# A change to a kernel

A Trainium2 kernel in raw Bass. Each change is traced through the code before it is run; then its result is given, and at the end why.

## The inputs

From the reference program:

~~~python
D_MODEL = 1024
BATCH = 1
SEQ = 256
DEPTH = 2
GRID_W = 64
CTX_LEN = 256
D_MIX = 1024
HEAD_DIM = 64
EPS = 1e-6
A_GROUPS = 4
A_WIDTH = A_GROUPS * HEAD_DIM
CHUNK = 128
B_HEADS = 8
B_KV_HEADS = 2
B_GROUP = B_HEADS // B_KV_HEADS
B_WIDTH = B_HEADS * HEAD_DIM
B_KV_WIDTH = B_KV_HEADS * HEAD_DIM
Q_BLOCK = 128
ATTN_SCALE = HEAD_DIM ** -0.5
ROPE_THETA = 10000.0
HALF_ROT = HEAD_DIM // 2
ROPE_FREQS = HALF_ROT // 2
C_HEADS = 4
C_WIDTH = C_HEADS * HEAD_DIM
M_CHUNK = 128
F_BIAS_LO = 3.0
F_BIAS_HI = 6.0
SPLIT_SIZES = (A_WIDTH, A_WIDTH, A_WIDTH,
               B_WIDTH, B_KV_WIDTH, B_KV_WIDTH, B_WIDTH,
               C_WIDTH, C_WIDTH, C_WIDTH, C_WIDTH, C_WIDTH, 4 * C_HEADS)
D_IN = 3 * A_WIDTH + 2 * B_WIDTH + 2 * B_KV_WIDTH + 5 * C_WIDTH + 4 * C_HEADS
N_MIXERS = 4
N_HEADS = D_MODEL // HEAD_DIM
RMS_EPS = 1e-6
NEG_INF = -1e30
ATTN_QBLOCK = 128
MOBA_BLOCK = 256
MOBA_TOPK = 3
MOBA_QCHUNK = 32
MLA_HEADS = N_HEADS
MLA_Q_LORA = 3 * D_MODEL // 8
def setup_inputs(seed=0):
    out = dict(first_inputs(seed))
    for name, value in second_inputs(seed + 1).items():
        if name != "x":
            out[name + "_2"] = value
    return out
def setup_inputs(seed=0):
    import zlib
    import numpy as np
    out = dict(_drawn_inputs(seed))
    spreads = {}
    factors = {'b_ada': 4.994,
     'g_norm': 6.622,
     'b_s': 8.0,
     'g_q': 8.0,
     'g_k': 8.0,
     'g_head': 8.0,
     'norm_mix_2': 5.507,
     'norm_final_2': 2.846,
     'b_q_norm_2': 8.0,
     'b_kv_norm_2': 8.0,
     'ffn_conv_b_2': 3.706}
    for name, (base, spread) in spreads.items():
        noise = np.random.default_rng([zlib.crc32(name.encode()), seed]).standard_normal(out[name].shape)
        drawn = base * np.exp(spread * noise) if base else spread * noise
        out[name] = jnp.asarray(drawn.astype(out[name].dtype))
    for name, factor in factors.items():
        out[name] = (out[name] * factor).astype(out[name].dtype)
    return out
~~~

## The kernel

This version passes the check below. Parts that the changes do not touch are left out, as marked.

~~~python
from contextlib import ExitStack
import numpy as np
import concourse.bass as bass
from concourse import mybir
F32 = mybir.dt.float32
F32R = mybir.dt.float32r
ALU = mybir.AluOpType
ACT = mybir.ActivationFunctionType
AXX = mybir.AxisListType.X
P = 128
D = 1024
KD = D // P
SEQ, CTX = 256, 256
# ... lines 14 to 112 left out
class Signals:
    def __init__(self, nc, ctx, known):
        self.nc, self.ctx, self.known = nc, ctx, known
        self.sems, self.value, self.reached, self.raiser = {}, {}, {}, {}
        self.seen, self.alias = {}, {}
# ... lines 118 to 122 left out
    def raises(self, key, by=1):
        sem = self.sem(key[0])
        self.value[key[0]] += by
        assert key not in self.reached, key
        self.reached[key] = self.value[key[0]]
        return sem, by
    def when(self, key):
        return self.sem(key[0]), 1 if self.known is None else self.known[key]
    def due(self, eng, *keys):
        points = []
        for key in keys:
            while not isinstance(key, list) and key in self.alias:
                key = self.alias[key]
            if isinstance(key, list):
                points += self.due(eng, *key)
            elif key is not None:
                sem, value = self.when(key)
# ... lines 140 to 144 left out
class Use:
    def __init__(self, mem, name, n, fill, free, before):
        self.mem, self.empty = mem, before
        kind = name.rstrip("0123456789")
        self.full = (f"{kind}_filled_by_{fill}", name, n)
        self.read = {who: (f"{kind}_read_by_{who}", name, n) for who in free}
        self.freed = list(self.read.values())
class Buffer:
    def __init__(self, name, mem):
        self.name, self.mem, self.n, self.before = name, mem, 0, []
    def take(self, fill, free):
        u = Use(self.mem, self.name, self.n, fill, free, self.before)
        self.n += 1
        self.before = u.freed
        return u
class Ring:
    def __init__(self, name, mems):
        self.buffers, self.n = [Buffer(f"{name}{i}", m) for i, m in enumerate(mems)], 0
    def take(self, fill, free=("dve",)):
        self.n += 1
        return self.buffers[(self.n - 1) % len(self.buffers)].take(fill, free)
    def last_reads(self):
        return [k for b in self.buffers for k in b.before]
class Stage:
    def __init__(self, name):
        self.name = name
        self.pe = self.act = self.dve = self.pool = None
class Piece:
    pass
def program(nc, known, stream, vecs, con, x_in, gate_w, gate_b, b_s, w_s, out):
    with ExitStack() as ctx:
        sg = Signals(nc, ctx, known)
        raises, when, due, alias = sg.raises, sg.when, sg.due, sg.alias
        kdup_read, gm_mixed = [None], {}
        def sb(name, shape, dt=F32):
            return ctx.enter_context(nc.sbuf_tensor(name, shape, dt))
# ... lines 181 to 192 left out
        AV = sb("AV", [P, TT, 4, HD])
# ... lines 194 to 201 left out
        MOD = sb("MOD", [P, 2, 24, 2])
# ... lines 203 to 211 left out
        CUM = sb("CUM", [P, 2, 2, TT, C_HEADS])
# ... lines 213 to 222 left out
        def con_(name):
            return C[:, CON[name][0]:CON[name][1]]
# ... lines 225 to 232 left out
        def factor(i):
            return flat(KDUP[:])[:, SEQ * i:SEQ * (i + 1)]
# ... lines 235 to 246 left out
        ABANK = ring_of(banks[4:8])
# ... lines 248 to 259 left out
        def take(n, split=True, at=None):
# ... lines 261 to 318 left out
        def tick(who):
            return raises((f"{who}_step", sg.value.get(f"{who}_step", 0) + 1))
        def ticked(who):
            return sg.sem(f"{who}_step"), sg.value[f"{who}_step"]
# ... lines 323 to 326 left out
        LN_EXP = "natural_log_exp_and_others"
        class AdaPair:
            def __init__(self, l, i, cs, room):
                self.l, self.i, self.cs, self.room = l, i, cs, room
                for c in cs:
                    c.used = ("ada_chunk_used", c.i)
            def take(self, ring, copied_by="dve"):
                self.row, self.turned = ring.take("pe", (copied_by,)), ring.take("pe", ("dve",))
# ... lines 335 to 355 left out
            def add_bias(self, e):
# ... lines 357 to 359 left out
                if i < 4:
                    bias = vec("b_ada", 24 * l, 24).rearrange("p (h j) -> p h j", h=3)[:, 0:2, 2 * i:2 * i + 2]
                    made = MOD[:, l].rearrange("p (h j) v -> p h j v", h=3)[:, 0:2, 2 * i:2 * i + 2, :]
                    x = u.mem[:, 0:8].rearrange("p (h j v) -> p h j v", h=2, v=2)
                    bias = bias.unsqueeze(3).broadcast_to([P, 2, 2, 2])
                else:
                    at = 16 + 4 * (i - 4)
                    made, x = MOD[:, l, at:at + 4], u.mem[:, 0:8].rearrange("p (j v) -> p j v", v=2)
                    bias = spread(vec("b_ada", 24 * l + at, 4), 4, 2)
                nc.vector.tensor_tensor(made, x, bias, ALU.add).then_inc(*raises(u.read["dve"]))
# ... lines 370 to 376 left out
            def made(self):
                return [("gain_made", self.l, self.i)] if self.i < 4 else self.turned.freed
        class AdaBeside:
            def __init__(self, pairs, ring, after):
                self.pairs, self.ring, self.steps = pairs, ring, 2 * len(pairs) + 1
                self.after = after
# ... lines 383 to 403 left out
        def start(pairs):
# ... lines 405 to 502 left out
            def dve(e):
# ... lines 504 to 510 left out
                for l in range(2):
                    g = vec("g_qk", 2 * l)
                    nc.vector.tensor_scalar(g, g, HD ** -0.5, None, ALU.mult).then_inc(*tick("dve"))
                    e.wait_ge(*ticked("dve"))
# ... lines 515 to 542 left out
        def norm(name, src, nk, n, width, ready, gain, shift=None, dst=0, op_free=None, in_place=False,
# ... lines 544 to 580 left out
            def pe(e):
                for point in due(e, tot.empty, ("ones_set",)):
                    e.wait_ge(*point)
                for k in range(nk):
                    for point in due(e, sq[k].full):
                        e.wait_ge(*point)
                    nc.tensor.matmul(tot.mem[:, 0:n], ONES[:], sq[k].mem[:, 0:n], start=(k == 0),
                                          stop=(k == nk - 1)).then_inc(*raises(sq[k].read["pe"] if k < nk - 1 else ("norm_sum", name)))
# ... lines 589 to 596 left out
            def dve(e):
# ... lines 598 to 601 left out
                for k in range(nk + 2):
# ... lines 603 to 609 left out
                    for v, q in parts:
# ... lines 611 to 614 left out
                        if in_place:
                            ins.then_inc(*raises(ri.read["dve"] if (last and k == nk - 1) else ("normed", name, k, v)))
# ... lines 617 to 621 left out
            def act(e):
                act_sum(e)
                if not in_place:
                    act_operand(e)
# ... lines 626 to 633 left out
        class SquareSum:
            def __init__(self, name, src, nk, reader=("act",)):
                self.name, self.src, self.nk = name, src, nk
                self.sq = [tile.take("act", ("pe",)) for _ in range(nk)]
                self.tot = ABANK.take("pe", reader)
                self.full = ("square_sum", name)
                self.sq[-1].freed[:] = [self.full]
            def square(self, e, k):
                for point in due(e, self.sq[k].empty):
                    e.wait_ge(*point)
                nc.scalar.activation(self.sq[k].mem[:, 0:SEQ], self.src(k), ACT.Square).then_inc(*raises(self.sq[k].full))
            def add(self, e, ks):
                for k in ks:
# ... lines 647 to 651 left out
                    nc.tensor.matmul(self.tot.mem[:, 0:SEQ], ONES[:], self.sq[k].mem[:, 0:SEQ], start=(k == 0),
                                     stop=(k == self.nk - 1)).then_inc(
                        *raises(self.sq[k].read["pe"] if k < self.nk - 1 else self.full))
# ... lines 655 to 658 left out
            nc.scalar.activation(out, src, ACT.Ln, bias=bias,
                                 scale=1.0 if scale is None else scale).then_inc(*raises(read))
            for point in due(e, read):
                e.wait_ge(*point)
            nc.scalar.activation(out, out, ACT.Exp, scale=-0.5).then_inc(*raises(("factor_made", name)))
# ... lines 664 to 683 stand in the diff
                                                   OPH[:, dst + k, lo:lo + SEQ].bitcast(F32), ALU.mult,
                                                   ALU.subtract).then_inc(*raises(("scaled_lo_made", name, k)))
            s.act, s.dve = act, dve
            s.block = lambda k: [("scaled_hi_made", name, k), ("scaled_lo_made", name, k)]
            s.done = [("scaled_hi_made", name, nk - 1), ("scaled_lo_made", name, nk - 1)]
            return s
        def turn_factor(name, u, src, e, ready):
            for point in due(e, u.empty, ready):
                e.wait_ge(*point)
            for b in range(SEQ // P):
                mm = nc.tensor.transpose(u.mem[:, P * b:P * (b + 1)], src[:, P * b:P * (b + 1)], ident)
            mm.then_inc(*raises(u.full))
        def take_columns(name, u, at, e):
            for point in due(e, u.full):
                e.wait_ge(*point)
            n = SEQ // P
            nc.vector.tensor_copy(FCOL[:, at:at + n],
                                  u.mem[:, 0:SEQ].rearrange("p (a b) -> p a b", b=P)[:, :, 0]).then_inc(*raises(u.read["dve"]))
        class SplitOperand:
            def __init__(self, name, blocks, n, ready, op_free):
                self.name, self.blocks, self.n, self.ready, self.op_free = name, blocks, n, ready, op_free
            def act(self, e, k):
                for point in due(e, self.op_free, self.ready[k]):
                    e.wait_ge(*point)
                nc.scalar.activation(OPH[:, k, 0:self.n], self.blocks[k], ACT.Copy).then_inc(
                    *raises(("y_hi_made", self.name, k)))
            def dve(self, e, k):
                for point in due(e, self.op_free, self.ready[k], ("y_hi_made", self.name, k)):
                    e.wait_ge(*point)
                nc.vector.tensor_tensor(OPL[:, k, 0:self.n], self.blocks[k], OPH[:, k, 0:self.n].bitcast(F32),
                                        ALU.subtract).then_inc(*raises(("y_lo_made", self.name, k)))
            def block(self, k):
                return [("y_hi_made", self.name, k), ("y_lo_made", self.name, k)]
        class Job:
            def __init__(self, parts, who, evict, turn=None):
                self.parts, self.who, self.evict, self.turn = parts, who, evict, turn
                self.after_first = None
                self.ring = self.op_block = None
# ... lines 722 to 780 left out
            def act(e):
                split_ahead(e, "act", first.s + 2)
                for j in jobs[s.begun:]:
                    empty_bank(e, "act", j)
            def dve(e):
                split_ahead(e, "dve", first.s + 2)
                for j in jobs[s.begun:]:
                    empty_bank(e, "dve", j)
# ... lines 789 to 892 left out
                def act(e):
                    for point in due(e, u.full):
                        e.wait_ge(*point)
                    nc.scalar.activation(VB[:], u.mem[:].rearrange("p (t n) -> p t n", n=P), ACT.Copy).then_inc(
                        *raises(u.read["act"]))
# ... lines 898 to 909 left out
                def dve(e):
                    for point in due(e, u.full, ("gate_b_loaded",)):
                        e.wait_ge(*point)
                    nc.vector.tensor_tensor(GATE[:], u.mem[:, 0:64].rearrange("p (t n) -> p t n", n=16),
                                            GB[:, l, :].unsqueeze(1).broadcast_to([P, TT, 16]),
                                            ALU.add).then_inc(*raises(u.read["dve"]))
# ... lines 916 to 927 left out
        class HeadNorms:
            def __init__(self, l, pr, last_scored):
                self.l, self.last_scored, self.ring = l, last_scored, BESIDE
                n = T if l == 0 else SEQ
                self.blocks = {"k": (KB, T, vec("g_qk", 2 * l + 1), pr.keys)}
                for b in range(4):
                    self.blocks[b] = (QB + b, n, vec("g_qk", 2 * l), pr.q[b])
                self.t, self.tot, self.k_ready, self.q_ready = {}, {}, [], {}
            def square(self, b):
                l, (at, m, g, ready), st = self.l, self.blocks[b], stage(f"qk{self.l}_square")
                t = self.t[b] = small.take("act", ("dve",))
                def act(e):
                    for point in due(e, ready, t.empty):
                        e.wait_ge(*point)
                    nc.scalar.activation(t.mem[:, 0:m], proj(at)[:, 0, 0:m], ACT.Square).then_inc(*raises(t.full))
                st.act = act
            def scale(self, b):
                l, (at, m, g, ready), st = self.l, self.blocks[b], stage(f"qk{self.l}_scale")
                t, tot = self.t[b], self.ring.take("pe", ("act",))
                def pe(e):
                    for point in due(e, t.full, tot.empty, ("constants_loaded",)):
                        e.wait_ge(*point)
                    nc.tensor.matmul(tot.mem[:, 0:m], con_("blk"), t.mem[:, 0:m], start=True, stop=True).then_inc(
# ... lines 951 to 961 left out
                def dve(e):
                    for point in due(e, ("head_factor", l, b)):
                        e.wait_ge(*point)
                    x = proj(at)[:, 0, 0:m]
                    nc.vector.scalar_tensor_tensor(x, x, g, t.mem[:, 0:m], ALU.mult, ALU.mult).then_inc(
                        *raises(("head_scaled", l, b)))
                st.pe, st.act, st.dve = pe, act, dve
            def rotate_keys(self):
# ... lines 970 to 973 left out
                def pe(e):
                    kn = proj(KB)[:, 0, :]
                    for kv in range(2):
# ... lines 977 to 981 left out
                        nc.tensor.matmul(plain[kv].mem[:], con_("dup")[:, half], kn, start=True, stop=True).then_inc(
                            *raises(plain[kv].full))
                def dve(e):
                    for kv in range(2):
# ... lines 986 to 988 left out
                        nc.vector.tensor_tensor(tv, turned[kv].mem[:, 0:SEQ], con_("sin1"), ALU.mult).then_inc(
# ... lines 990 to 992 left out
                        nc.vector.tensor_copy(KDUP[:, kv, SEQ:T], plain[kv].mem[:, SEQ:T]).then_inc(*tick("dve"))
# ... lines 994 to 1000 left out
            def rotate(self, b):
# ... lines 1002 to 1005 left out
                def pe(e):
                    for point in due(e, ("head_scaled", l, b), turned.empty):
                        e.wait_ge(*point)
                    nc.tensor.matmul(turned.mem[:, 0:SEQ], con_("rot16"), x, start=True, stop=True).then_inc(
                        *raises(turned.full))
                def dve(e):
                    for point in due(e, turned.full):
                        e.wait_ge(*point)
                    nc.vector.tensor_tensor(t.mem[:, 0:SEQ], turned.mem[:, 0:SEQ], con_("sin1"), ALU.mult).then_inc(
                        *raises(turned.read["dve"]))
                    nc.vector.tensor_tensor(x, x, con_("cos1"), ALU.mult).then_inc(*tick("dve"))
                    for point in due(e, turned.freed):
                        e.wait_ge(*point)
                    e.wait_ge(*ticked("dve"))
                    nc.vector.tensor_tensor(x, x, t.mem[:, 0:SEQ], ALU.add).then_inc(*raises(t.read["dve"]))
                st.pe, st.dve = pe, dve
        class CausalPairs:
            def __init__(self, name, parts, v, ready, v_ready, turned_by, masked_by, lo):
                self.name, self.parts, self.v, self.ready, self.v_ready = name, parts, v, ready, v_ready
                self.turned_by, self.masked_by, self.lo = turned_by, masked_by, lo
                self.S, self.E, self.T, self.O, self.full = {}, {}, {}, {}, {}
                self.twin = twin[1]
# ... lines 1028 to 1083 left out
            def dve_step(self, e, what, p):
                if what == "max":
# ... lines 1086 to 1089 left out
                    if self.masked_by == "dve":
                        nc.vector.tensor_tensor(own, own, low, ALU.add).then_inc(*tick("dve"))
                        e.wait_ge(*ticked("dve"))
# ... lines 1093 to 1142 left out
        class HeadPairs:
            def __init__(self, name, blocks, ready, lag, scores):
                self.name, self.blocks, self.ready, self.lag = name, blocks, ready, lag
                self.rings = scores
                self.n = len(blocks)
                self.steps, self.units = self.n + lag + 3, self.n
                self.S, self.E, self.T, self.O, self.full = [], [], [], [], []
# ... lines 1150 to 1285 left out
        class Gmlp:
            def __init__(self, l, pr, ws_key):
                self.l, self.pr, self.ws_key = l, pr, ws_key
                self.ring = BESIDE if l == 0 else OPAIR
                self.ntt = TT if l == 0 else SEQ // P
                self.nh, self.n = self.ntt // 2, self.ntt * P
                self.mean, self.var = RS[:, 0, 0:4 * self.ntt], RS[:, 1, 0:4 * self.ntt]
                self.groups = AV[:, 0:self.ntt].rearrange("p t g d -> p (t g) d")
# ... lines 1294 to 1304 left out
                def pool(e):
                    for point in due(e, self.pr.ready("au", "az")):
                        e.wait_ge(*point)
                    for j in range(2):
                        u, z = proj(AU + j)[:, 0, 0:self.n], proj(AZ + j)[:, 0, 0:self.n]
                        nc.gpsimd.tensor_tensor(u, u, z, ALU.mult).then_inc(*raises(("u_gated", l, j)))
                st.dve, st.pool = dve, pool
            def square(self):
                st, l = stage(f"gmlp{self.l}_square"), self.l
                self.sq = [large.take("act", ("dve",)) for _ in range(self.nh)]
                def act(e):
                    e.wait_ge(*when(("v_centred", l)))
                    for i in range(self.nh):
                        for point in due(e, self.sq[i].empty):
                            e.wait_ge(*point)
                        nc.scalar.activation(self.sq[i].mem[:].rearrange("p (t g d) -> p t g d", t=2, d=HD),
                                             AV[:, 2 * i:2 * i + 2], ACT.Square).then_inc(*raises(self.sq[i].full))
# ... lines 1322 to 1339 left out
                def dve(e):
                    e.wait_ge(*when(("v_rstd", l)))
                    nc.vector.tensor_tensor(self.groups, self.groups, spread(self.var, ng, HD), ALU.mult).then_inc(
                        *raises(("v_normed", l)))
# ... lines 1344 to 1379 left out
        class Recurrent:
            def __init__(self, l, pr):
                self.l, self.pr = l, pr
                self.ntt = TT if l == 0 else SEQ // P
                self.units = {}
            def gates(self):
                return GATE[:].rearrange("p t (d g h) -> p d g t h", d=2, g=2)
            def log_forget(self):
                st, l, gates = stage(f"gate{self.l}_log"), self.l, self.gates()
                def dve(e):
                    for point in due(e, self.pr.gates):
                        e.wait_ge(*point)
                    for d in range(2):
                        nc.vector.tensor_copy(LF[:, 3, d], gates[:, d, 1]).then_inc(*tick("dve"))
                    e.wait_ge(*ticked("dve"))
                    nc.vector.scalar_tensor_tensor(LF[:, 0], LF[:, 3], -1.0, LF[:, 3], ALU.mult, ALU.min).then_inc(
                        *raises(("forget_abs", l)))
                    nc.vector.tensor_scalar(LF[:, 3], LF[:, 3], 0.0, None, ALU.min).then_inc(*tick("dve"))
                    e.wait_ge(*ticked("dve"))
# ... lines 1399 to 1432 left out
            def cumulate(self):
# ... lines 1434 to 1447 left out
                def dve(e):
                    for point in due(e, self.R.empty):
                        e.wait_ge(*point)
                    nc.vector.memset(R[:, 0:2 * P], 0.0).then_inc(*tick("dve"))
# ... lines 1452 to 1460 left out
                    e.wait_ge(*ticked("dve"))
# ... lines 1462 to 1465 left out
            def running_maxima(self):
# ... lines 1467 to 1473 left out
                def dve(e):
                    for point in due(e, wt.full):
                        e.wait_ge(*point)
                    for rows, step in ((slice(32, 48), 1), (slice(96, 112), -1)):
                        x = wt.mem[rows, 0:P][:, ::step]
                        nc.vector.tensor_tensor_scan(self.CM[rows, :][:, ::step], x, ONES[rows, :], -3e38, ALU.max,
                                                     ALU.mult).then_inc(*tick("dve"))
                    nc.vector.tensor_scalar(self.S1, wt.mem[:, 0:P], con_("row_gate"), con_("row_one"), ALU.mult,
                                            ALU.add).then_inc(*raises(wt.read["dve"]))
                    e.wait_ge(*ticked("dve"))
# ... lines 1484 to 1489 left out
                    nc.vector.tensor_tensor(self.L.mem[:].rearrange("p (t s) -> p t s", s=P),
                                            self.S1.unsqueeze(1).broadcast_to([P, TT, P]),
                                            spread(con_("chunk_of"), TT, P), ALU.mult).then_inc(*raises(self.L.full))
                st.pe, st.dve = pe, dve
            def carry_maxima(self):
# ... lines 1495 to 1500 left out
                total = CUM[:, 1].rearrange("p d t h -> p (d t) h")
# ... lines 1502 to 1509 left out
                def dve(e):
                    nc.vector.memset(self.W.rearrange("p (d k c) -> p d k c", d=2, k=2)[:, :, 0, 0:16],
                                     1.0).then_inc(*tick("dve"))
                    nc.vector.memset(blocks[:, at[0], :], 0.0).then_inc(*tick("dve"))
# ... lines 1514 to 1516 left out
                    for i in range(4):
                        e.wait_ge(*ticked("dve"))
                        nc.vector.tensor_tensor(top[:, by[i], :], blocks[:, at[i], :], seen[:, by[i], :],
                                                ALU.max).then_inc(*(raises(gb.read["dve"]) if i == 3 else tick("dve")))
                        if i < 3:
                            e.wait_ge(*ticked("dve"))
# ... lines 1523 to 1530 left out
                    nc.vector.tensor_tensor(two(DW[:, 0]), before, two(MTOP[:]), ALU.subtract).then_inc(*tick("dve"))
                    nc.vector.tensor_tensor(DW[:, 1], GI[:], MTOP[:], ALU.subtract).then_inc(*raises(("decay_args", l)))
                def act(e):
                    nc.scalar.preload_act_table_set(LN_EXP)
                    e.wait_ge(*when(("decay_args", l)))
                    nc.scalar.activation(DW[:], DW[:], ACT.Exp).then_inc(*raises(("decays", l)))
                st.pe, st.dve, st.act = pe, dve, act
            def row_maxima(self):
# ... lines 1539 to 1546 left out
                def dve(e):
# ... lines 1548 to 1556 left out
                    nc.vector.tensor_tensor(self.Z.mem[:].rearrange("p (h t) -> p h t", t=P),
                                            self.S2.unsqueeze(1).broadcast_to([P, 4, P]),
                                            spread(con_("head_of"), 4, P), ALU.mult).then_inc(*raises(self.Z.full))
                st.pe, st.dve = pe, dve
            def token_maxima(self):
# ... lines 1562 to 1571 left out
                def dve(e):
                    for point in due(e, nb.full):
                        e.wait_ge(*point)
                    x = nb.mem[:, 0:32].rearrange("p (d c) -> p d c", d=2)
                    nc.vector.tensor_tensor(two(IG[:, 1]), x, two(CUM[:, 0]), ALU.subtract).then_inc(*tick("dve"))
                    nc.vector.tensor_tensor(two(IG[:, 0]), x, self.before, ALU.add).then_inc(*raises(nb.read["dve"]))
                def act(e):
                    nc.scalar.preload_act_table_set(LN_EXP)
                    for point in due(e, nb.freed):
                        e.wait_ge(*point)
                    nc.scalar.activation(IG[:], IG[:], ACT.Exp).then_inc(*raises(("inter_weights", l)))
# ... lines 1583 to 1633 left out
            def begin(self, tt):
# ... lines 1635 to 1666 left out
                def dve(e):
                    for d, mask in ((0, "up"), (1, "low")):
                        for point in due(e, u.D[d].full, u.e[d].empty, ("constants_loaded",)):
                            e.wait_ge(*point)
                        nc.vector.tensor_tensor(u.e[d].mem[:].rearrange("p (h t) -> p h t", t=P),
                                                u.D[d].mem[:].rearrange("p (h t) -> p h t", t=P),
                                                con_(mask).unsqueeze(1).broadcast_to([P, 4, P]), ALU.add).then_inc(
# ... lines 1674 to 1694 left out
            def finish(self, tt):
                st, l, u = stage(f"chunk{self.l}_finish"), self.l, self.units[tt]
                A = [banks[2 + r].take("pe", ("dve",)) for r in range(2)]
# ... lines 1698 to 1717 left out
                def dve(e):
                    for point in due(e, u.I[1].full, ("inter_weights", l)):
                        e.wait_ge(*point)
                    for r in range(2):
                        nc.vector.tensor_tensor(DEN[:, r], v(u.I[r])[:, :, HD].rearrange("p (d j) -> p d j", j=2),
                                                weight(0, r), ALU.mult).then_inc(*tick("dve"))
# ... lines 1724 to 1732 left out
                    for r in range(2):
                        nc.vector.tensor_tensor(DEN[:, r], DEN[:, r],
                                                v(A[r])[:, :, HD].rearrange("p (d j) -> p d j", j=2),
                                                ALU.add).then_inc(*tick("dve"))
# ... lines 1737 to 1741 left out
                    for r in range(2):
                        nc.vector.scalar_tensor_tensor(RD[:, r], DEN[:, r], -1.0, weight(1, r), ALU.mult,
                                                       ALU.max).then_inc(*tick("dve"))
                    e.wait_ge(*ticked("dve"))
                    nc.vector.tensor_tensor(RD[:], RD[:], DEN[:], ALU.max).then_inc(*tick("dve"))
                    e.wait_ge(*ticked("dve"))
                    nc.vector.reciprocal(RD[:], RD[:]).then_inc(*tick("dve"))
                    e.wait_ge(*ticked("dve"))
                    nc.vector.tensor_tensor(X8, X8, spread(RD[:].rearrange("p r d j -> p (r d j)"), 8, HD),
                                            ALU.mult).then_inc(*tick("dve"))
                    e.wait_ge(*ticked("dve"))
# ... lines 1753 to 1756 left out
        class RecurrentOut:
            def __init__(self, l, pr, last):
                self.l, self.pr, self.last = l, pr, last
                self.ring = BESIDE if l == 0 else ring_of(banks[4:6])
                self.ntt = TT if l == 0 else SEQ // P
                self.n, self.ng = self.ntt * P, 2 * self.ntt
                self.r = LF[:, 0].rearrange("p d t h -> p (d t h)")[:, 0:2 * self.ng]
                self.h = [proj(CQ + j)[:, 0, 0:self.n] for j in range(2)]
            def square(self):
# ... lines 1766 to 1793 left out
                def dve(e):
                    e.wait_ge(*when(("h_rstd", l)))
                    for j in range(2):
                        x = self.h[j].rearrange("p (g d) -> p g d", d=HD)
                        nc.vector.tensor_tensor(x, x, spread(self.r[:, ng * j:ng * (j + 1)], ng, HD),
                                                ALU.mult).then_inc(*raises(("h_normed", l, j)))
# ... lines 1800 to 1825 left out
                def pool(e):
                    for point in due(e, self.pr.ready("cz", "co")):
                        e.wait_ge(*point)
                    for j in range(2):
                        z, o = proj(CZ + j)[:, 0, 0:n], proj(CO + j)[:, 0, 0:n]
                        nc.gpsimd.tensor_tensor(z, z, o, ALU.mult).then_inc(*raises(("c_gates", l, j)))
# ... lines 1832 to 1861 left out
        class Parts:
            def __init__(self, product):
                self.product = product
            def take_step(self, n):
                pass
            def pe_step(self, e, n):
                i, ks = n
                if ks is not None:
                    self.product.fill_part(e, self.product.jobs[i], ks)
            def step(self, e, who, n):
                i, ks = n
                if ks is None:
                    self.product.empty_bank(e, who, self.product.jobs[i])
            def pool_step(self, e, n):
                pass
        class Jobs:
            def __init__(self, product, apart=False):
                self.product, self.apart = product, apart
            def take_step(self, n):
                pass
# ... lines 1882 to 1891 left out
            def pool_step(self, e, n):
                pass
        def in_turn(s, plan, first):
            for what, n in plan:
                what.take_step(n)
            def pe(e):
# ... lines 1898 to 1904 stand in the diff
            def dve(e):
                first.split_first(e, "dve")
                for what, n in plan:
                    what.step(e, "dve", n)
            def pool(e):
                for what, n in plan:
                    what.pool_step(e, n)
# ... lines 1912 to 1939 left out
        def rotate(name, n_groups, group, nb, lhsT, cos, sin, ready, tables_ready=None):
# ... lines 1941 to 1983 left out
        def ffn(l, ready, op_free, lo, hidden):
            total = SquareSum(f"ffn{l}", x_block, KD)
            operand = scaled_operand(f"ffn{l}", x_block, KD, lambda k: vec("norm_ffn", KD * l + k), ready, op_free,
# ... lines 1987 to 2157 left out
        def mla_k(factor_ready):
            c, = take(1)
            jobs = []
            for a in range(0, 8, 2):
                parts = [(c, lambda m, j=j: m[:, j * SEQ:(j + 1) * SEQ], 2,
                          lambda k, b=a + j: (cols(c, k, b * P, P, 1024), op(3 + k, 0, SEQ))) for j in range(2)]
                def evict(e, u, a=a):
                    for point in due(e, factor_ready):
                        e.wait_ge(*point)
                    rr = factor(2).unsqueeze(1).broadcast_to([P, 2, SEQ])
# ... lines 2168 to 2180 left out
                            e.wait_ge(*point)
                        nc.scalar.activation(V3[:, tt, 512 * half:512 * half + 512], u.mem[:], ACT.Copy,
                                             scale=FCOL[:, 2 + tt:3 + tt]).then_inc(*raises(u.read["act"]))
                    jobs.append(Job(parts, "act", evict_v))
            return jobs
# ... lines 2186 to 2192 stand in the diff
                    e.wait_ge(*point)
                nc.tensor.matmul(bank.mem[:, 0:SEQ], con_("rot16"), kr, start=True, stop=True).then_inc(
                    *raises(bank.full))
            def dve(e):
                for point in due(e, bank.full, t.empty):
# ... lines 2198 to 2212 stand in the diff
        pairs = []
        area = [[PROJ[:, i * CHUNK:(i + 1) * CHUNK]] for i in range(5)]
        for i, at in enumerate(((None, area[0]), (area[1], area[2]), (area[3], area[4]), (None, None))):
            scale = take(1, False, at=at[0])
            shift = take(1, False, at=at[1])
# ... lines 2218 to 2221 left out
        for l in range(2):
# ... lines 2223 to 2375 left out
            for j in range(at.steps):
# ... lines 2377 to 2381 left out
                if l == 0 and j < mod.steps:
# ... lines 2383 to 2393 left out
            wo = w_out_product(l, wo_chunks, sp.block, gate_made[l].made())
            x_ready = wo.block
            op_free = wo.used
        def x_block(k):
            return X[:, k, 0:SEQ]
        def plain_norm(name, gains, k0, ready, op_free, in_place=False):
            return norm(name, x_block, KD, SEQ, D, ready, lambda v, k: vec(gains, k0 + k), op_free=op_free,
# ... lines 2401 to 2408 stand in the diff
                if n in self.pes:
                    self.pes[n](e)
            def step(self, e, who, n):
                todo = self.acts if who == "act" else self.dves
# ... lines 2413 to 2419 stand in the diff
                operand.act(e)
                nc.scalar.preload_act_table_set(LN_EXP)
                split_hi(e, operand.ahead)
                rest_act(e)
            def dve(e):
                operand.dve(e)
                split_lo(e, operand.ahead)
                rest_dve(e)
            s.act, s.dve, s.pe = act, dve, lambda e: total.add(e, range(6))
# ... lines 2429 to 2433 left out
        def first_final_act(e):
            inverse_root(e, "first_final", factor(0), sum1.tot.mem[:, 0:SEQ], 1.0 / D, sum1.full, sum1.tot.read["act"])
            for k in range(KD):
                for point in due(e, ("x_normed", k)):
                    e.wait_ge(*point)
                sum2.square(e, k)
# ... lines 2440 to 2454 left out
        def mix0_dve(e):
            for point in due(e, ("factor_made", "norm_mix0"), ("factor_made", "first_final")):
                e.wait_ge(*point)
            nc.vector.tensor_tensor(factor(1), factor(1), factor(0), ALU.mult).then_inc(*raises(("mix0_factor",)))
            e.wait_ge(*when(("mix0_factor",)))
            nc.vector.tensor_tensor(factor(2), con_("cos2"), factor(1), ALU.mult).then_inc(*raises(("moba_cos",)))
            nc.vector.tensor_tensor(factor(3), con_("sin2"), factor(1), ALU.mult).then_inc(*raises(("moba_sin",)))
# ... lines 2462 to 2474 left out
        F, A, V_ = (lambda name, what=what: [(qkv_jobs, (what, qkv.at[name]))] for what in ("fill", "act", "dve"))
        Ra, Rb = (lambda i, what=what: [(rt, (what, i))] for what in ("turn", "add"))
# ... lines 2477 to 2479 left out
        plan = [F("q0"), A("q0"), V_("q0"), F("k0"), A("k0"), [(mix0, 0)], V_("k0"), [(mix0, 1)],
# ... lines 2481 to 2487 left out
                F("v1"), A("v1"), s_(5), Ra(3), Ra(7), t_(4), Rb(3), Rb(7), V_("v1"), n_(5),
# ... lines 2489 to 2492 left out
        in_turn(moba, [item for items in plan for item in items], qkv)
# ... lines 2494 to 2500 left out
        lat_ready = lambda i: la.jobs[2 - i // 2].u.freed
        sumkv = SquareSum("kv_norm", lambda k: lat(3 + k), 2, ("dve",))
        sumq = SquareSum("q_norm", lat, 3, ("dve",))
        opkv = scaled_operand("kv_norm", lambda k: lat(3 + k), 2, lambda k: vec("kv_norm", k),
                              lambda k: lat_ready(3 + k), ff.used, low, dst=3)
        opq = scaled_operand("q_norm", lat, 3, lambda k: vec("q_norm", k), lat_ready, ff.used, low)
        la.jobs[2].after_first = lambda e: sumkv.add(e, range(2))
        fbank2 = ABANK.take("pe", ("dve",))
        key = mla_shared_key(lat_ready(5), ("factor_made", "norm_mix1"))
        def mix1_act(e):
            inverse_root(e, "norm_mix1", factor(0), sumx.tot.mem[:, 0:SEQ], 1.0 / D, sumx.full, sumx.tot.read["act"])
        def mix1_dve(e):
            for point in due(e, sumx.tot.read["act"]):
# ... lines 2514 to 2526 stand in the diff
                    e.wait_ge(*point)
                width = KV_LORA if total is sumkv else Q_LORA
                nc.vector.scalar_tensor_tensor(out, total.tot.mem[:, 0:SEQ], 1.0 / width, factor(1), ALU.mult,
                                               ALU.add).then_inc(*raises(total.tot.read["dve"]))
# ... lines 2531 to 2550 stand in the diff
        mv = mla_v([("mla_columns",)])
        mq += mla_q(slice(2, 3), [("factor_made", "q_norm")])
        for j in mk + mv:
            j.op_block = opkv.block
        kind = {"K": mk, "Q": mq, "V": mv}
        order = [kind[name[0]][int(name[1])] for name in MLA_ORDER]
        mj = product("mla_jobs", order, opq.block, PBANK)
        mj.pe = mj.act = mj.dve = None
        alias[("mla_columns",)] = fbank2.read["dve"]
# ... lines 2560 to 2562 left out
        rq = rotate("mla_rotate", 4, lambda i: QN[:, block_of[f"r{i}"]:block_of[f"r{i}"] + 1, :], 1, con_("rot16"),
                    con_("cosm"), con_("sinm"), lambda i: given[f"r{i}"])
        rows, few_rows = lambda r: slice(64 * r, 64 * r + 64), lambda p, r: slice(64 * (p % 2) + 32 * r,
                                                                                 64 * (p % 2) + 32 * r + 32)
        at = CausalPairs("mla", [lambda p, r: (QN[rows(r), block_of[f"n{p}"], :], KN[rows(r), p, :]),
                                 lambda p, r: (QN[few_rows(p, r), block_of[f"r{p // 2}"], :], lat(5)[few_rows(p, r)])],
                         lambda b, h: V3[:, b, h * HD:(h + 1) * HD],
                         lambda p: [given[f"n{p}"], rq.ready[p // 2], mk[p // 2].u.freed, ("shared_key_given",)],
                         lambda p: [mv[2 * (p // 4) + t].u.freed for t in range(2)], "dve", "pe", high)
        mla = stage("mla")
# ... lines 2573 to 2575 left out
        L, (J, K, V_) = (lambda i: full(Jobs(la), i)), (
            lambda i, name=name: full(Jobs(mj, True), MLA_ORDER.index(f"{name}{i}")) for name in "QKV")
        Ra, Rb = (lambda i, what=what: [(rq, (what, i))] for what in ("turn", "add"))
        M = lambda i: [(mix1, i)]
        Z = lambda name: [(Jobs(mj, True), ("low", MLA_ORDER.index(name)))]
# ... lines 2581 to 2588 stand in the diff
                sc(3), mx(3), ou(0), ex(3), tu(1), tk(1), J(4), n_(3), we(1), V_(2),
                sc(4), mx(4), ou(1), ex(4), tu(2), tk(2), J(5), n_(4), Ra(3), we(2), Rb(3), Z("Q5"), V_(3),
                sc(5), mx(5), ou(2), ex(5), tu(3), tk(3), Z("V3"), J(6), n_(5), we(3),
                sc(6), mx(6), ou(3), ex(6), tu(4), tk(4), W(0, range(0, 3)), n_(6), we(4), Z("Q6"),
                sc(7), mx(7), ou(4), ex(7), tu(5), tk(5), W(0, range(3, 5)), n_(7), we(5), ou(5),
                tu(6), tk(6), W(1, range(0, 3)), W(0, range(5, 6)), we(6), ou(6), W(1, range(3, 4)), tu(7), tk(7),
                W(0, range(6, 7)), we(7), ou(7), W(0, range(7, 8)), W(0, None), W(1, range(4, 8)), W(1, None)]
        plan = [item for items in plan for item in items]
        in_turn(mla, plan, la)
# ... lines 2598 to 2733 left out
~~~

## The check

Each version is built for the chip and then run in the instruction-level simulator with its race detector on. The run must end, and the outputs must be finite and agree with the reference within bounds. A version can fail by a data race, a semaphore race, a deadlock, NaN or inf, wrong values, a read of memory that it has not written, or a refusal by the build. The simulator fills memory that was never written with NaN and refuses most reads of bytes that still belong to an earlier tile.

## Change 1, to the kernel above

~~~diff
--- before.py
+++ after.py
@@ -664,20 +664,20 @@
         def scaled_operand(name, src, nk, gain, ready, op_free, lo, dst=0, summed=None, gain_ready=None):
             s = Piece()
             s.ahead = len(split_list) + 2
-            def act(e):
+            def act(e, ks=range(nk)):
                 for point in due(e, op_free, gain_ready):
                     e.wait_ge(*point)
-                for k in range(nk):
+                for k in ks:
                     for point in due(e, ready(k)):
                         e.wait_ge(*point)
                     nc.scalar.activation(OPH[:, dst + k, lo:lo + SEQ], src(k), ACT.Identity, bias=0.0,
                                          scale=gain(k)).then_inc(*raises(("scaled_hi_made", name, k)))
                     if summed is not None:
                         summed.square(e, k)
-            def dve(e):
+            def dve(e, ks=range(nk)):
                 for point in due(e, op_free, gain_ready):
                     e.wait_ge(*point)
-                for k in range(nk):
+                for k in ks:
                     for point in due(e, ready(k), ("scaled_hi_made", name, k)):
                         e.wait_ge(*point)
                     nc.vector.scalar_tensor_tensor(OPL[:, dst + k, lo:lo + SEQ], src(k), gain(k),
@@ -1898,7 +1898,6 @@
                 for what, n in plan:
                     what.pe_step(e, n)
             def act(e):
-                nc.scalar.preload_act_table_set(LN_EXP)
                 first.split_first(e, "act")
                 for what, n in plan:
                     what.step(e, "act", n)
@@ -2186,7 +2185,7 @@
         def mla_shared_key(ready, factor_ready):
             s = Piece()
             bank = ABANK.take("pe", ("dve",))
-            t = tile.take("dve", ("dve",))
+            t = tile.take("dve", ("pool",))
             kr = lat(5)
             def pe(e):
                 for point in due(e, ready, bank.empty):
@@ -2198,15 +2197,16 @@
                     e.wait_ge(*point)
                 nc.vector.tensor_tensor(t.mem[:, 0:SEQ], bank.mem[:, 0:SEQ], con_("sinm"), ALU.mult).then_inc(
                     *raises(bank.read["dve"]))
-                nc.vector.tensor_tensor(kr, kr, con_("cosm"), ALU.mult).then_inc(*tick("dve"))
+            def pool(e):
                 for point in due(e, bank.freed):
                     e.wait_ge(*point)
-                e.wait_ge(*ticked("dve"))
-                nc.vector.tensor_tensor(kr, kr, t.mem[:, 0:SEQ], ALU.add).then_inc(*raises(t.read["dve"]))
+                nc.gpsimd.tensor_tensor(kr, kr, con_("cosm"), ALU.mult).then_inc(*tick("pool"))
+                e.wait_ge(*ticked("pool"))
+                nc.gpsimd.tensor_tensor(kr, kr, t.mem[:, 0:SEQ], ALU.add).then_inc(*raises(t.read["pool"]))
                 for point in due(e, t.freed, factor_ready):
                     e.wait_ge(*point)
-                nc.vector.tensor_tensor(kr, kr, factor(0), ALU.mult).then_inc(*raises(("shared_key_given",)))
-            s.pe, s.dve = pe, dve
+                nc.gpsimd.tensor_tensor(kr, kr, factor(0), ALU.mult).then_inc(*raises(("shared_key_given",)))
+            s.pe, s.dve, s.pool = pe, dve, pool
             return s
         x_loaded = lambda k: (f"x{k // 2}_loaded", 0)
         room = [flat(KDUP[:])[:, 512 * i:512 * (i + 1)] for i in range(2)]
@@ -2401,8 +2401,8 @@
                         in_place=in_place)
         low, high = 0, SEQ
         class Extra:
-            def __init__(self, pes, acts, dves):
-                self.pes, self.acts, self.dves, self.steps = pes, acts, dves, 1000
+            def __init__(self, pes, acts, dves, pools={}):
+                self.pes, self.acts, self.dves, self.pools = pes, acts, dves, pools
             def take_step(self, n):
                 pass
             def pe_step(self, e, n):
@@ -2413,7 +2413,8 @@
                 if n in todo:
                     todo[n](e)
             def pool_step(self, e, n):
-                pass
+                if n in self.pools:
+                    self.pools[n](e)
         def normalised_stage(name, operand, total, rest_act, rest_dve):
             s = stage(name)
             def act(e):
@@ -2514,13 +2515,16 @@
                 e.wait_ge(*point)
             nc.vector.tensor_scalar(factor(1), sumx.tot.mem[:, 0:SEQ], EPS / D, EPS * EPS, ALU.mult,
                                     ALU.add).then_inc(*raises(sumx.tot.read["dve"]))
-        def squares(total, ready):
+        def latent_operand(*which):
             def act(e):
-                for k in range(total.nk):
-                    for point in due(e, ready(k)):
-                        e.wait_ge(*point)
-                    total.square(e, k)
-            return act
+                for total, operand, ks in which:
+                    for k in ks:
+                        total.square(e, k)
+                    operand.act(e, ks)
+            def dve(e):
+                for total, operand, ks in which:
+                    operand.dve(e, ks)
+            return act, dve
         def latent_dve(total, out):
             def dve(e):
                 for point in due(e, total.full, sumx.tot.read["dve"]):
@@ -2531,20 +2535,16 @@
             return dve
         def latent_act(total, out):
             return lambda e: inverse_root(e, total.name, out, out, None, total.tot.read["dve"], ("latent_log", total.name))
-        def kv_act(e):
-            squares(sumkv, lambda k: lat_ready(3 + k))(e)
-            opkv.act(e)
-        def q_act(e):
-            squares(sumq, lat_ready)(e)
-            opq.act(e)
-        KV, KVF, KVC, QO, QF, KEY, X1 = range(7)
+        made = [latent_operand((sumkv, opkv, (1,))), latent_operand((sumkv, opkv, (0,)), (sumq, opq, (2,))),
+                latent_operand((sumq, opq, (0, 1)))]
+        KVF, KVC, QF, KEY, X1, A0, A1, A2 = range(8)
         mix1 = Extra({KVC: lambda e: turn_factor("mla", fbank2, factor(2), e, ("factor_made", "kv_norm")),
                       QF: lambda e: sumq.add(e, range(3)), KEY: key.pe},
-                     {X1: mix1_act, KV: kv_act, KVF: latent_act(sumkv, factor(2)), QO: q_act,
-                      QF: latent_act(sumq, factor(3))},
-                     {X1: mix1_dve, KV: opkv.dve, KVF: latent_dve(sumkv, factor(2)),
-                      KVC: lambda e: take_columns("mla", fbank2, 2, e), QO: opq.dve,
-                      QF: latent_dve(sumq, factor(3)), KEY: key.dve})
+                     {X1: mix1_act, KVF: latent_act(sumkv, factor(2)), QF: latent_act(sumq, factor(3)),
+                      A0: made[0][0], A1: made[1][0], A2: made[2][0]},
+                     {X1: mix1_dve, KVF: latent_dve(sumkv, factor(2)),
+                      KVC: lambda e: take_columns("mla", fbank2, 2, e), QF: latent_dve(sumq, factor(3)), KEY: key.dve,
+                      A0: made[0][1], A1: made[1][1], A2: made[2][1]}, {KEY: key.pool})
         mk = mla_k([("factor_made", "kv_norm")])
         mq = mla_q(slice(0, 1), [("factor_made", "q_norm")])
         mq += mla_q(slice(1, 2), [("factor_made", "q_norm")])
@@ -2581,8 +2581,8 @@
         sc, mx, ex, n_, tu, tk, we, ou = (lambda p, what=what: [(at, (what, p))] for what in (
             "score", "max", "exp", "norm", "turn", "turned", "weigh", "out"))
         W = lambda i, ks: [(beside, (i, ks))]
-        plan = [L(0), M(X1), L(1), M(KV), M(KVF), L(2), M(QO), K(0), M(KVC), M(KEY), K(1),
-                M(QF), J(0), Ra(0), Rb(0),
+        plan = [L(0), M(X1), M(A0), L(1), M(A1), M(KVF), L(2), M(A2), K(0), M(KVC), M(QF), M(KEY), K(1),
+                J(0), Ra(0), Rb(0),
                 sc(0), mx(0), ex(0), J(1), K(2), Ra(1), K(3), n_(0), Rb(1), Z("K3"),
                 sc(1), mx(1), ex(1), J(2), n_(1), J(3), Z("Q2"), Ra(2), Rb(2),
                 sc(2), mx(2), ex(2), tu(0), tk(0), V_(0), n_(2), V_(1), we(0),
~~~

### Trace

1. The diff, hunk by hunk.
- `scaled_operand`: `act` and `dve` take `ks`, default `range(nk)`. This touches OPH, OPL, `scaled_hi_made` and `scaled_lo_made`.
- `in_turn`: the table preload at the head of `act` goes.
- `mla_shared_key`: three of its four vector operations, those on `kr = lat(5)`, move to GpSimd. `t` is now read by "pool", and `pool_step`, `tile_read_by_pool` and `shared_key_given` are raised there.
- `Extra`: gains `pools` and loses `steps`.
- `squares` is replaced by `latent_operand`, which squares and then splits for chosen `ks`.
- `kv_act` and `q_act` go. `made` holds three groups: kv 1; kv 0 with q 2; q 0 and 1. `mix1` is rebuilt.
- The plan places A0 after L(0), A1 after L(1), A2 after L(2), and QF before KEY.

2. `ks`. Other callers pass no `ks` and keep all blocks. For kv the order is k=1, then k=0. Both keys live on the cumulative `scaled_hi_made`, so key 0 gets the larger value. Could a consumer pass on key 1 and read block 0? `opkv.done` names `nk - 1`, which is now made first, but the printed consumers set `j.op_block = opkv.block`, which is asked per k. The q product is given `opq.block` too. No printed line uses `done` of these operands, so this closes on the printed code.

3. Preload. `inverse_root` still runs Ln and Exp in `mix1_act`. The Trainium skill's page "ScalarE: Activation LUTs" says that a back-end pass puts a table load before every activation that needs one. Removing the early preload therefore costs at most later loads. Closed.

4. Shared key on GpSimd. PE reads `kr` and raises `bank.full`. DVE waits for `bank.full` and `t.empty`, writes `t`, and raises `bank.read["dve"]`. Pool waits for `bank.freed`, which is that key. The write of `t`, the PE read of `kr` and the load of the constants all lie behind it.
The first Pool operation writes `kr` and ticks `pool_step`. `e.wait_ge(*ticked("pool"))` precedes the add. The add raises `t.read["pool"]`, and `t.freed` is waited for before the multiply by `factor(0)`, along with `norm_mix1`.
Operand legality: does any Pool operand lie in PSUM? `bank.mem` is read only by the DVE operation. `kr` feeds a matmul as an operand, so it is in SBUF; `t`, the constants and `factor(0)` (a view of KDUP) are in SBUF too. Each consecutive Pool pair has a wait, so the warning about unsynchronised cores is met. The next taker of `t`'s buffer inherits `freed` with the Pool key. `CausalPairs` waits for `("shared_key_given",)`, now raised after the last Pool write. Closed.

5. Is the Pool function called? `mix1` receives `{KEY: key.pool}`, and `in_turn.pool` calls `what.pool_step`. The other `Extra` uses get `{}`. The lost `steps` field has no printed reader.

6. Which job feeds which latent? `lat_ready(i) = la.jobs[2 - i // 2].u.freed`: blocks 4 and 5 come from job 0, 3 and 2 from job 1, and 1 and 0 from job 2. A0 takes kv k=1, which is lat(4), after L(0). A1 takes kv 0 = lat(3) and q 2 = lat(2), after L(1). A2 takes lat(0) and lat(1), after L(2). The placement agrees with the jobs.

7. Can the new plan lock? ACT at KVF waits for the kv factor chain. DVE waits for `sumkv.full`, raised by `la.jobs[2].after_first` within L(2) on PE. The squares of lat(4) and lat(3) are issued at A0 and A1, before KVF, so PE gets both. If `sumq.sq[2]` shares a buffer with a kv square, its `empty` is raised by the same L(2) add, which needs nothing later on ACT. PE then fills K(0), turns at KVC, and adds the q squares at QF after ACT's A2. DVE reaches QF after A2 and KVC. KEY's PE step follows and feeds DVE and Pool. No cycle appears.

8. The waits in front of the squares. The removed body had, for each k, `for point in due(e, ready(k)): e.wait_ge(*point)` and then `total.square(e, k)`. The new body is
`for k in ks: total.square(e, k)` followed by `operand.act(e, ks)`.
Does `square` wait for its source? Its only wait is `due(e, self.sq[k].empty)`, the release of its destination tile by an earlier PE reader. It then issues `nc.scalar.activation(self.sq[k].mem..., self.src(k), ACT.Square)`. The wait for `ready(k)` stands in `operand.act`, which is issued after the square.

9. By hand.
A0: ACT issues Square of lat(4); only afterwards does `opkv.act` wait for `jobs[0].u.freed`. Before it comes X1, whose `inverse_root` waits for `sumx.full` and its own Ln. Neither is the eviction key of job 0.
A1: right after L(1), ACT issues Square of lat(3), then waits for job 1 in `opkv.act`. The q square of lat(2) follows that wait and is safe, because it comes from the same job.
A2: Square of lat(0) and lat(1) comes right after L(2); the wait for job 2 is only in the later `opq.act`.

10. Can another order cover it? The la evictions are left out, so both writers are tried.
If DVE evicts, no wait on ACT orders its write before the square at A1 or A2, and the queues run independently.
If ACT evicts, A0 may be covered by the in-order increment of the Ln that X1 waits for. At A1 the eviction of job 1 and the square of lat(3) have no printed wait on that eviction between them.
The Trainium skill's page "VectorE: DVE Perf Modes" warns that a same-engine read after write needs a semaphore, and it names a stale ScalarE accumulator case. `inverse_root` itself waits between its Ln and Exp on the same buffer.
`sq[0].empty` names an older PE read of the tile, not the latent's eviction. `Jobs.step` is left out, so an unseen wait there cannot be ruled out, but the removed lines were the ones supplying this order.

11. Weighing. The splits, the Pool key and the plan hold. The unguarded squares of lat(4), lat(3), lat(0) and lat(1) are met first, at A0 or at A1 depending on the evicting engine. The latent bytes are read by ACT with nothing ordering the eviction's write before them. The race detector should report this before values are compared. Forecast: a data race on the latent blocks.

Verdict before the run: it fails with a data race (chance of passing: 14 in 100).

### Result

The version failed with a data race.

~~~text
RaceCondition: Single-core race (core 0)
READ(AV) without proper synchronization with prior op WRITE(AV) which is Activation instruction #597, but this READ is only synchronized with Activation instructions through #592.
Prior Instruction I-10253 : ACT Activation out=[dt.float32@AV_set+768:[[1024, 128], [1, 256]]] in=[dt.float32@bank2_set+768:[[1024, 128], [1, 256]], 0, 1, 0] func=ActivationFunctionType.Copy  update:S[bank_read_by_act]++1
Current Instruction I-10257 : ACT Activation out=[dt.float32@TILE0_set:[[1024, 128], [1, 256]]] in=[dt.float32@AV_set+768:[[1024, 128], [1, 256]], 0, 1, 0] func=ActivationFunctionType.Square  update:S[tile_filled_by_act]++1
~~~

## Trying a fix

Steps 8 and 9 found this fault: Activation I-10257 squares `AV_set+768` without a wait for the eviction I-10253, Activation #597; the read is ordered only through #592. `latent_operand` must wait for each block's `lat_ready` key before `total.square`, as the removed `squares` did, for both latents.

~~~diff
--- before.py
+++ after.py
@@ -2520,4 +2520,6 @@
                 for total, operand, ks in which:
                     for k in ks:
+                        for point in due(e, lat_ready(3 + k if total is sumkv else k)):
+                            e.wait_ge(*point)
                         total.square(e, k)
                     operand.act(e, ks)
~~~

Every latent square, kv or q, now waits for the eviction of its own job, with the same keys that `operand.act` waits for next. Those jobs stand earlier in the plan, so the wait adds no cycle. The remaining risk is a second fault behind the first, in the Pool chain on `lat(5)`, in the reuse of `t` or of `factor(0)`, or in left-out lines. Passing is the likelier outcome. Chance of passing: 83 in 100.

The patched version passed the check.

The run confirms that `latent_operand` lacked a wait and that nothing else in the change fails the check; the patched version was not run on a chip. The patch cures the fault. The new wait precedes each square of both latents, and `operand.act` asks for the same keys straight afterwards, so no part of the change is given up. The preload removal and the Pool chain passed with it, but no run tested either alone.

## Why change 1 failed

The deciding rule comes from the message: a read must be ordered by a wait or an explicit drain after the write it depends on, even when one engine issues both. Before the change, the `due(e, ready(k))` in `squares` supplied that order for each block. The Trainium skill's page "VectorE: DVE Perf Modes" agrees. Its measured stale cases are VectorE ones and a ScalarE accumulator output used as `scale`, not a plain ScalarE Copy followed by Square, so harm on a chip is possible but unsettled.

The trace in hindsight. Step 8 decided it, with step 10's ScalarE branch. Step 11 overreaches: it counts `lat(4)` among squares read "with nothing ordering the eviction's write before them". If ACT evicts job 0, X1's Ln is issued later on ACT and is waited for, as step 10 allowed; the evictor of job 0 is unprinted, so that one stays open. The reported block is therefore likely `lat(3)` at A1, though the message does not name it. Steps 9 and 10 rested on unprinted evictions.

The failing run settles that ACT evicts the reported block and that no hidden wait covers it. The patched version keeps the Pool key, the preload removal and the new plan, and they pass the check together. No second fault showed.

To carry over. When a helper that waits, then reads is inlined or its loops are merged, check that each read still follows its source's wait or another wait that orders the write before it, even when the same engine wrote the source and the wait survives in the next call.
